# A change to a kernel

A Trainium2 kernel in raw Bass. Each change is traced through the code before it is run; then its result is given, and at the end why.

## The inputs

From the reference program:

~~~python
D_MODEL = 1024
BATCH = 1
SEQ = 2048
DEPTH = 1
D_MIX = D_MODEL
DN_WIDTH = D_MIX // 2
DN_HEADS = 4
DN_HEAD_DIM = DN_WIDTH // DN_HEADS
DN_CONV = 4
DN_CHUNK = 64
CF_WIDTH = D_MIX - DN_WIDTH
CF_KERNEL = 31
IN_COLS = 4 * DN_WIDTH + 2 * DN_HEADS + 2 * CF_WIDTH
N_GROUPS = 8
EXPERTS_PER_GROUP = 8
N_EXPERTS = N_GROUPS * EXPERTS_PER_GROUP
TOP_K = 2
D_EXPERT = D_MODEL // 2
MOE_BLOCK = 128
EPS = 1e-6
N_MOD = 6
kernel_name = "hybrid_deltanet_conformer_hmoe_block"
F32 = jnp.float32
_drawn_inputs = setup_inputs
def setup_inputs(seed: int = 0) -> dict:
    key = jax.random.key(seed)
    ks = jax.random.split(key, 32)
    L, D = DEPTH, D_MODEL
    nrm = lambda k, shape, s: jax.random.normal(k, shape, F32) * s
    gain = lambda k, shape: 1.0 + 0.02 * jax.random.normal(k, shape, F32)
    dt = jnp.exp(jax.random.uniform(ks[7], (L, DN_HEADS), F32) * (math.log(0.1) - math.log(1e-3)) + math.log(1e-3))
    return {
        "x": nrm(ks[0], (BATCH, SEQ, D), 1.0),
        "c": nrm(ks[1], (BATCH, D), 1.0),
        "w_ada": nrm(ks[2], (L, D, N_MOD * D), 0.5 * D ** -0.5),
        "b_ada": nrm(ks[3], (L, N_MOD * D), 0.02),
        "norm_pre_mix": gain(ks[4], (L, D)),
        "norm_post_mix": gain(ks[5], (L, D)),
        "w_in": nrm(ks[6], (L, D, IN_COLS), D ** -0.5),
        "dn_conv_w": nrm(ks[8], (L, DN_CONV, 3 * DN_WIDTH), DN_CONV ** -0.5),
        "dn_a_log": jnp.log(jax.random.uniform(ks[9], (L, DN_HEADS), F32, 1.0, 16.0)),
        "dn_dt_bias": dt + jnp.log(-jnp.expm1(-dt)),
        "dn_norm_w": gain(ks[10], (L, DN_HEAD_DIM)),
        "cf_pw1_b": nrm(ks[11], (L, 2 * CF_WIDTH), 0.02),
        "cf_dw_w": nrm(ks[12], (L, CF_KERNEL, CF_WIDTH), CF_KERNEL ** -0.5),
        "cf_dw_b": nrm(ks[13], (L, CF_WIDTH), 0.02),
        "cf_ln_w": gain(ks[14], (L, CF_WIDTH)),
        "cf_ln_b": nrm(ks[15], (L, CF_WIDTH), 0.02),
        "w_out": nrm(ks[16], (L, D_MIX, D), D_MIX ** -0.5),
        "norm_pre_ffn": gain(ks[17], (L, D)),
        "norm_post_ffn": gain(ks[18], (L, D)),
        "w_router_group": nrm(ks[19], (L, D, N_GROUPS), D ** -0.5),
        "b_router_group": nrm(ks[20], (L, N_GROUPS), 0.01),
        "w_router_expert": nrm(ks[21], (L, D, N_EXPERTS), D ** -0.5),
        "b_router_expert": nrm(ks[22], (L, N_EXPERTS), 0.01),
        "w_gate": nrm(ks[23], (L, N_EXPERTS, D, D_EXPERT), D ** -0.5),
        "w_up": nrm(ks[24], (L, N_EXPERTS, D, D_EXPERT), D ** -0.5),
        "w_down": nrm(ks[25], (L, N_EXPERTS, D_EXPERT, D), D_EXPERT ** -0.5),
    }
def setup_inputs(seed=0):
    import zlib
    import numpy as np
    out = dict(_drawn_inputs(seed))
    spreads = {}
    factors = {'cf_ln_b': 2.693, 'norm_post_ffn': 8.0, 'b_router_expert': 2.887}
    for name, (base, spread) in spreads.items():
        noise = np.random.default_rng([zlib.crc32(name.encode()), seed]).standard_normal(out[name].shape)
        drawn = base * np.exp(spread * noise) if base else spread * noise
        out[name] = __import__('jax').numpy.asarray(drawn.astype(out[name].dtype))
    for name, factor in factors.items():
        out[name] = (out[name] * factor).astype(out[name].dtype)
    return out
~~~

## The kernel

This version passes the check below. Parts that the changes do not touch are left out, as marked.

~~~python
from contextlib import ExitStack
import numpy as np
import concourse.bass as bass
from concourse import mybir
from concourse.alu_op_type import AluOpType as ALU
P = 128
SEQ, D = 2048, 1024
NCH = SEQ // P
KD = D // P
HEADS, HD = 4, 128
DNW = HEADS * HD
CFW = D - DNW
# ... lines 13 to 20 left out
NE = NG * EPG
NR = NG + NE
DE = 512
KE = DE // P
EPS = 1e-6
# ... lines 26 to 44 stand in the diff
ACT = mybir.ActivationFunctionType
AXX = mybir.AxisListType.X
CH_C, CH_NPRE, CH_NFFN = 0, KD, 2 * KD
CH_DNW = 3 * KD
CH_CFB = CH_DNW + QKVG * DNT
# ... lines 50 to 53 left out
C_ID, C_UI, C_US, C_LS, C_ONE, C_LV = 0, 1, 2, 3, 4, 5
# ... lines 55 to 64 left out
def rows(side):
    return slice(side * BK, side * BK + BK)
def placed(src, dst):
    seen, at = {}, {}
    for h, half in BLOCKS:
# ... lines 70 to 77 left out
def over_cols(ap, n):
    return ap.unsqueeze(2).to_broadcast([ap.shape[0], ap.shape[1], n])
def over_heads(ap, n):
    return ap.unsqueeze(1).to_broadcast([ap.shape[0], n, ap.shape[1]])
def build_mixer(nc, t, dram):
    sems = []
    with ExitStack() as own:
        def sb(name, shape, dt=F32):
            return own.enter_context(nc.sbuf_tensor(name, shape, dt))
        def sem(name):
            sems.append(nc.alloc_semaphore(name))
            return sems[-1]
        xin = sb("xin", [P, D])
        junk = sb("junk", [P, D], BF16)
        hT = sb("hT", [P, KD, P])
# ... lines 93 to 137 left out
        def ps(name, shape):
            return own.enter_context(nc.psum_tensor(name, shape, F32))
        wide = ps("wide_ps", [P, D])
# ... lines 141 to 150 left out
        (x_loaded, x_ss, x_var, x_rstd, xn_ready, xnT_ps, hT_ready) = map(sem, (
            "x_loaded", "x_ss", "x_var", "x_rstd", "xn_ready", "xnT_ps", "hT_ready"))
        (cfa_ps, cfb_ps, q_ps, k_ps, v_ps, z_ps) = map(sem, (
            "cfa_ps", "cfb_ps", "q_ps", "k_ps", "v_ps", "z_ps"))
        (cfa_evac, cfb_evac, q_evac, k_evac, v_evac, z_evac) = map(sem, (
            "cfa_evac", "cfb_evac", "q_evac", "k_evac", "v_evac", "z_evac"))
        halo_dn, halo_cf, glu_done, cf_tap, dn_tap, z_ready = map(sem, (
            "halo_dn", "halo_cf", "glu_done", "cf_tap", "dn_tap", "z_ready"))
        (ba_biased, ba_neg, ba_exp, ba_ln, beta_den, softplus, g_ready, gU_ready, dec_ps, gates_ps,
         dec_exp, gates_exp, EU_masked, EU_ready) = map(sem, (
            "ba_biased", "ba_neg", "ba_exp", "ba_ln", "beta_den", "softplus", "g_ready", "gU_ready",
            "dec_ps", "gates_ps", "dec_exp", "gates_exp", "EU_masked", "EU_ready"))
        (qkv_act, qk_sq, kr_ps, vr_ps, ssq_ps, ssn_ready, ssk_ready, ssk_eps, k_copied, kdec_ready,
         k_scale, sqk_ready, vs_ready, kk_ps, attn_ps, KT_ready, attnT_ready) = map(sem, (
            "qkv_act", "qk_sq", "k_rows_ps", "v_rows_ps", "ssq_ps", "ssn_ready", "ssk_ready", "ssk_eps",
            "k_copied", "kdec_ready", "k_scale", "sqk_ready", "vs_ready", "kk_ps", "attn_ps", "KT_ready", "attnT_ready"))
        (mask_done, n0_ready, t0_ps, t0_ready, p_ps, q_ready, nt_ps, nt_ready, p6_ps, p6_ready, n6_ps,
         m_ready) = map(sem, (
            "mask_done", "n0_ready", "t0_ps", "t0_ready", "p_ps", "q_ready_", "nt_ps", "nt_ready", "p6_ps",
            "p6_ready", "n6_ps", "m_ready"))
        (kS_ps, eS_ready, x_ready, oS_ps, vn_ps, vn_ready, oa_ps, dS_ps, S_decayed, S_ready, o_step, o_ss, o_rs,
         o_gated, oT_ps, oT_ready) = map(sem, (
            "kS_ps", "eS_ready", "xv_ready", "oS_ps", "vn_ps", "vn_ready", "oa_ps", "dS_ps", "S_decayed", "S_ready",
            "o_step", "o_ss", "o_rs", "o_gated", "oT_ps", "oT_ready"))
        csum_half, csum_ready, vsum_half, vsum_ready = map(sem, (
            "channel_sum_half", "channel_sum", "square_sum_half", "square_sum"))
        (mean_ps, xc_ready, xc_sq, var_ps, lnr_var, lnr_ready, lnd_ready, lnr_ps, cfn_ready, cf_ready) = map(sem, (
            "mean_ps", "xc_ready", "xc_sq", "var_ps", "lnr_var", "lnr_ready", "lnd_ready", "lnr_ps", "cfn_ready",
            "cf_ready"))
        (xr_loaded, mix_ps, mix_ss, mix_var, mix_rstd, mix_normed, x1_ready, x1_ss, x1_var, x1_rstd,
         h2n_ready, x1_out, h2n_out, h2T_ps, h2T_ready, lg_ps, lg_ready, lg_out, o_den, consts_set) = map(sem, (
# ... lines 182 to 184 left out
        masks_set, inverse_step = sem("masks_set"), sem("inverse_step")
        params_in, rows_in, g1_in, wr_in, bias_cleared, bias_in, adab_in, adab_ps, adab_set, c_silu, selc_set, decay_exp = map(sem, (
            "params_in", "rows_in", "g1_in", "w_r_in", "bias_cleared", "bias_in", "ada_bias_in", "ada_bias_ps", "ada_bias_set", "c_silu", "tile_rows_set", "decay_exp"))
        wa_in = [sem(f"w_ada_in{n}") for n in range(ADA_FIRST)]
        win_in = [sem(f"w_in_in{n}") for n in range(6)]
        wout_in = [sem("w_out_in0"), sem("w_out_in1")]
        ada_ps, part_read, sum_ps, sum_read, g2_out, params_set = map(sem, (
# ... lines 192 to 209 left out
        def _(sp):
# ... lines 211 to 232 left out
            sp.dma_start(t.cst[:], dram["cst"]).then_inc(params_in, 16)
# ... lines 234 to 236 left out
            for n, (first, last) in enumerate(WIN_PARTS):
# ... lines 238 to 242 left out
                sp.dma_start(t.win[:, :, first:last], dram["w_in"][:, :, first:last]).then_inc(win_in[n], 16)
# ... lines 244 to 262 left out
        def _(pe):
# ... lines 264 to 313 left out
            def project_z(j, part):
                if isinstance(j, int) and j == 0:
                    pe.wait_ge(win_in[5], 16)
                pe.wait_ge((k_evac, v_evac)[part], j + 1)
# ... lines 318 to 322 left out
            def decays(j):
                pe.wait_ge(gU_ready, j + 1)
                pe.wait_ge(oT_ready, j)
                pe.matmul(b7[:], t.cst[:, C_LS, :], gU[:], start=True, stop=True).then_inc(dec_ps, 1)
                pe.matmul(m_gate[:, 0:4], t.cst[:, C_UI, :], g4, start=True, stop=True)
                pe.matmul(m_gate[:, 4:8], t.cst[:, C_ONE, :], g4, start=True, stop=True).then_inc(gates_ps, 1)
# ... lines 329 to 343 left out
            def ln_mean(i):
                pe.wait_ge(csum_ready, i + 1)
                pe.wait_ge(ssn_ready, i + 1)
                pe.matmul(m_mean, t.cst[:, C_ONE, :], csum, start=True, stop=True).then_inc(mean_ps, 1)
            def ln_var(i):
                pe.wait_ge(vsum_ready, i + 1)
                pe.matmul(m_var, lnsq[:, 0, :], t.cst[:, C_ONE, 0:1], start=True, stop=True).then_inc(var_ps, 1)
            def ln_spread(i):
                pe.wait_ge(lnd_ready, i + 1)
                pe.matmul(m_lnr, t.cst[:, C_ONE, :], lnd, start=True, stop=True).then_inc(lnr_ps, 1)
# ... lines 354 to 572 left out
        def _(act):
# ... lines 574 to 690 left out
            def mix_squares(i):
                act.wait_ge(mix_ps, i + 1)
                act.activation(junk[:], wide[:], ACT.Square, accum_out=ss1).then_inc(mix_ss, 1)
# ... lines 694 to 756 left out
            def row(a, n):
# ... lines 758 to 762 left out
            act.dma_start(t.gaterow[:], row(R_ALOG, 2 * HEADS)).then_inc(rows_in, 16)
            act.dma_start(t.dnn[:], row(R_DNN, HD)).then_inc(rows_in, 16)
            act.dma_start(t.rbias[:], row(R_RB, NR)).then_inc(rows_in, 16)
# ... lines 766 to 780 left out
            act.dma_start(t.G1[:], row(R_NPM, D)).then_inc(g1_in, 16)
# ... lines 782 to 807 left out
        def _(pool):
            def rsqrt_row(src, mid, dst, after, var, done, j):
                pool.wait_ge(after, j + 1)
# ... lines 811 to 825 left out
            def front_EU(j):
                pool.wait_ge(dec_exp, j + 1)
                pool.tensor_tensor(EU[:], EU[:], over_heads(t.cst[:, C_UI, :], HEADS), ALU.mult).then_inc(EU_masked, 1)
# ... lines 829 to 868 left out
            def first_n(i):
                pool.wait_ge(mask_done, i * (INV + 1) + 1)
                pool.wait_ge(nt_ps, i * INV)
                pool.tensor_tensor(NT[:, :, 0:2 * BK].rearrange("p b (s c) -> p b s c", s=2),
                                   identb.unsqueeze(1).unsqueeze(1).to_broadcast([P, 2, 2, BK]),
                                   AT[0][:].rearrange("p (b s) c -> p b s c", s=2), ALU.subtract).then_inc(n0_ready, 1)
            def ln_rstd(i):
# ... lines 876 to 879 left out
                pool.tensor_tensor(lnd, ident, lnr[:].to_broadcast([P, P]), ALU.mult).then_inc(lnd_ready, 1)
# ... lines 881 to 940 left out
        def _(dve):
# ... lines 942 to 1045 left out
            def state_values(i):
# ... lines 1047 to 1053 left out
                dve.tensor_tensor(xv[:], xv[:], eS[:], ALU.subtract).then_inc(x_ready, 1)
# ... lines 1055 to 1058 left out
            def level_q(i, l):
# ... lines 1060 to 1065 left out
                dve.tensor_tensor(Q[:].rearrange("p (b s) c -> p b s c", s=2),
                                  identb.unsqueeze(1).unsqueeze(1).to_broadcast([P, 2, 2, BK]), src,
                                  ALU.subtract).then_inc(q_ready, 1)
            def output(i):
# ... lines 1070 to 1079 left out
                dve.tensor_reduce(oss, o2[:], AXX, ALU.add).then_inc(o_ss, 1)
# ... lines 1081 to 1086 left out
            def post(i):
# ... lines 1088 to 1090 left out
                dve.scalar_tensor_tensor(h2n[:], wide[:], rs1, t.G1[:], ALU.mult, ALU.mult).then_inc(mix_normed, 1)
# ... lines 1092 to 1102 left out
            o2_ready, o_scaled, scale_biased = sem("o2_ready"), sem("o_scaled"), sem("scale_biased")
            def ada_read(n):
# ... lines 1105 to 1114 left out
                elif m == 2:
                    dve.wait_ge(g1_in, 16)
                    part = t.G1[:, 512 * u:512 * u + 512]
# ... lines 1118 to 1186 left out
            dve.tensor_reduce(selc[:], ident[:, 0:P:PT], AXX, ALU.add).then_inc(selc_set, 1)
# ... lines 1188 to 1190 left out
            dve.tensor_copy(t.cst[rows(1), C_LV + LEVELS - 1, 0:BK], t.cst[rows(1), C_ID, BK:P]).then_inc(masks_set, 1)
# ... lines 1192 to 1198 left out
            dve.tensor_scalar(t.dnn[:], t.dnn[:], float(HD) ** 0.5, None, ALU.mult)
# ... lines 1200 to 1226 left out
            with dve.Fori(1, NCH - 2) as i:
# ... lines 1228 to 1236 left out
def weights_of(dram, m, expert):
    w = dram[MATS[m]][bass.ds(expert, 1)]
    return w.rearrange("o (p k) f -> p (o k f)", p=P)
def load_long(eng, r, dram, m, expert, u):
    dst = r.longdn[u][:] if m == 2 else r.longgu[u][:, m * KD:(m + 1) * KD, :]
    eng.dma_start(dst.rearrange("p k f -> p (k f)"), weights_of(dram, m, expert)).then_inc(r.long_in[m][u], 16)
def load_short(sp, r, dram, m, expert, v):
    dst = r.shortdn[:, v] if m == 2 else r.shortgu[:, v, m * KD:(m + 1) * KD, :]
    sp.dma_start(dst.rearrange("p k f -> p (k f)"), weights_of(dram, m, expert)).then_inc(r.short_in[m], 16)
def long_expert(eng, r, a):
    return eng.value_load(r.info[0:1, bass.ds(a, 1)], min_val=0, max_val=NE - 1)
def short_expert(sp, r, j):
    return sp.value_load(r.info[0:1, bass.ds(j + LONG, 1)], min_val=0, max_val=NE - 1)
def build_routing(nc, r, t, dram):
    with ExitStack() as own:
        def sb(name, shape, dt=F32):
            return own.enter_context(nc.sbuf_tensor(name, shape, dt))
        def sem(name):
            return t.ctx.enter_context(nc.semaphore(name))
        lg = sb("lg_all", [P, NCH, NR])
        ids0 = sb("ids0", [P, NCH, 2], I32)
        io8 = sb("io8", [P, 2, NG])
        iop = sb("iop", [P, 1])
# ... lines 1260 to 1291 stand in the diff
            sp.dma_start(lg[:], dram["lg"].rearrange("t p e -> p t e")).then_inc(loaded, 16)
            sp.dma_start(ids0[:], dram["ids"]).then_inc(loaded, 16)
            sp.dma_start(io8[:], dram["io8"]).then_inc(loaded, 16)
            sp.dma_start(iop[:], dram["iop"]).then_inc(loaded, 16)
            sp.dma_start(rkc[:], dram["rkc"]).then_inc(loaded, 16)
            sp.wait_ge(info_ready, 1)
            long, short = long_expert(sp, r, 0), short_expert(sp, r, 0)
            for m in range(3):
                load_long(sp, r, dram, m, long, 0)
                load_short(sp, r, dram, m, short, 0)
            short = short_expert(sp, r, 1)
            sp.wait_ge(r.x_in, 16)
            for m in range(3):
                sp.wait_ge(r.short_in[m], 16)
                load_short(sp, r, dram, m, short, 1)
        @block.gpsimd
        def _(pool):
            pool.memset(r.xg[:], 0.0).then_inc(r.cleared, 1)
            pool.wait_ge(where_ready, 1)
            for n in range(2 * NCH):
                pool.tensor_scalar(stepoh[:, n, :], srow[:], stepf[:, n // NCH, n % NCH:n % NCH + 1], None,
# ... lines 1313 to 1317 left out
            pool.indirect_dma_start(out=r.xg[:], out_offset=None, in_=dram["h2"],
                                    in_offset=bass.IndirectOffsetOnAxis(ap=r.gcol[:], axis=0),
                                    bounds_check=SEQ - 1, oob_is_err=False).then_inc(r.x_in, 16)
# ... lines 1321 to 1328 left out
        def _(pe):
# ... lines 1330 to 1332 left out
            pe.matmul(cn, t.cst[:, C_ONE, :], tot[:], start=True, stop=True)
            pe.matmul(ccol, tot[:], t.cst[:, C_ONE, 0:1], start=True, stop=True).then_inc(rank_ps, 1)
            for half in range(2):
                c = slice(half * 512, half * 512 + 512)
                pe.matmul(rk[:, c], t.cst[:, C_US, :], mmv[:, c], start=True, stop=False)
# ... lines 1338 to 1348 stand in the diff
                pe.wait_ge(row_made, n + 1)
                pe.wait_ge(step_made, n + 1)
                mm = pe.matmul(tb[:, 0:STEPS + 2], rowoh[:, n, :], stepoh[:, n, :], start=(n == 0), stop=(n == 2 * NCH - 1))
            mm.then_inc(table_ps, 1)
        @block.vector
        def _(dve):
            count = [0]
            def then(ins):
# ... lines 1357 to 1362 stand in the diff
                then(dve.tensor_reduce(ix[:], eq[:], AXX, ALU.min))
# ... lines 1364 to 1380 stand in the diff
            then(dve.tensor_reduce(gm[:], G, AXX, ALU.max))
            dve.tensor_tensor(ge[:], G, over_cols(gm[:], NG), ALU.subtract).then_inc(shifted, 1)
            onehot(G, gm[:], ohg[:])
            ohg4 = ohg[:].unsqueeze(3).to_broadcast([P, NCH, NG, EPG])
            then(dve.tensor_tensor(V[:], E, ohg4, ALU.mult))
            then(dve.tensor_reduce(sel[:], V[:].rearrange("p t g e -> p t e g"), AXX, ALU.add))
            then(dve.tensor_reduce(m1[:], sel[:], AXX, ALU.max))
            onehot(sel[:], m1[:], oh1[:])
            then(dve.scalar_tensor_tensor(sel2[:], oh1[:], -1e30, sel[:], ALU.mult, ALU.add))
            then(dve.tensor_reduce(m2[:], sel2[:], AXX, ALU.max))
            onehot(sel2[:], m2[:], oh2[:])
            dve.tensor_tensor(ew[:], m2[:], m1[:], ALU.subtract).then_inc(need_e2, 1)
            then(dve.tensor_tensor(M1[:], ohg4, oh1[:].unsqueeze(2).to_broadcast([P, NCH, NG, EPG]), ALU.mult))
            then(dve.tensor_tensor(M2[:], ohg4, oh2[:].unsqueeze(2).to_broadcast([P, NCH, NG, EPG]), ALU.mult))
            then(dve.tensor_tensor(MM[:], M1[:], M2[:], ALU.add))
            for n in range(1, NCH):
                then(dve.tensor_tensor(CC[:, n], CC[:, n - 1], MM[:, n - 1], ALU.add))
            dve.tensor_tensor(tot[:].rearrange("p (g e) -> p g e", g=NG), CC[:, NCH - 1], MM[:, NCH - 1],
                              ALU.add).then_inc(m_ready, 1)
# ... lines 1400 to 1434 stand in the diff
            v3 = V[:].rearrange("p t g e -> p t (g e)")
            then(dve.tensor_tensor(v3, rk[:].rearrange("p (t e) -> p t e", t=NCH), over_heads(base[:], NCH), ALU.add))
            for k, M in enumerate((M1, M2)):
# ... lines 1438 to 1450 stand in the diff
                dve.tensor_scalar(rowoh[:, n, :], rowio[:], rowf[:, n // NCH, at], idf[:, n // NCH, at], ALU.is_equal,
                                  ALU.mult).then_inc(row_made, 1)
            dve.wait_ge(gexp, 1)
            then(dve.tensor_reduce(gs[:], ge[:], AXX, ALU.add))
            dve.wait_ge(e2, 1)
# ... lines 1456 to 1462 stand in the diff
            dve.tensor_scalar(r.tok[:].bitcast(I32), r.ids[:].bitcast(I32), 1, None,
                              ALU.logical_shift_right).then_inc(ready, 1)
            dve.wait_ge(ready, 1)
def build_experts(nc, r, t, dram):
    with ExitStack() as own:
        def sb(name, shape, dt=F32):
            return own.enter_context(nc.sbuf_tensor(name, shape, dt))
        def sem(name):
            return t.ctx.enter_context(nc.semaphore(name))
        xg, xT = r.xg, sb("xT", [P, KD, P])
        hs, hT = sb("hid", [P, DE]), sb("hidT", [P, KE, P])
        y = sb("y", [P, D])
        gcol, scol = r.gcol, sb("scatter_rows", [P, 1], U32)
        gate, up = (own.enter_context(nc.psum_tensor(n, [P, DE], F32)) for n in ("gate_ps", "up_ps"))
        xp = [own.enter_context(nc.psum_tensor(f"xT{n}_ps", [P, 4, P], F32)) for n in range(2)]
        hp = own.enter_context(nc.psum_tensor("hidT_ps", [P, KE, P], F32))
        yp = [own.enter_context(nc.psum_tensor(f"y{n}_ps", [P, 512], F32)) for n in range(2)]
        cleared, gcol_set, x_in = r.cleared, r.gcol_set, r.x_in
        (scol_set, y_out, xT_ps, xT_ready, gate_done, up_done, silu_done, hid_ready,
         hidT_done, hidT_ready, y0_done, y1_done, y0_ready, y1_ready) = map(sem, (
            "scatter_rows_set", "y_out", "xT_done", "xT_ready", "gate_done",
            "up_done", "silu_done", "hid_ready", "hidT_done", "hidT_ready", "y0_done", "y1_done", "y0_ready",
# ... lines 1485 to 1518 stand in the diff
            def gather(s):
                pool.wait_ge(x_in, 16 * s)
                pool.wait_ge(xT_ps, 2 * s)
                pool.tensor_copy(gcol[:], r.tok[:, bass.ds(s, 1)]).then_inc(gcol_set, 1)
                pool.wait_ge(gcol_set, s + 1)
                pool.wait_ge(cleared, 1)
                pool.indirect_dma_start(out=xg[:], out_offset=None, in_=dram["h2"],
                                        in_offset=bass.IndirectOffsetOnAxis(ap=gcol[:], axis=0),
                                        bounds_check=s + (SEQ - 1), oob_is_err=False).then_inc(x_in, 16)
            def scatter(s):
                pool.wait_ge(y_out, 16 * s)
                pool.tensor_copy(scol[:], r.ids[:, bass.ds(s, 1)]).then_inc(scol_set, 1)
# ... lines 1531 to 1534 left out
                pool.indirect_dma_start(out=dram["y"], out_offset=bass.IndirectOffsetOnAxis(ap=scol[:], axis=0),
                                        in_=y[:], in_offset=None,
                                        bounds_check=s + (2 * SEQ - 1), oob_is_err=False).then_inc(y_out, 16)
            gather(1)
            with pool.Fori(0, steps) as s:
# ... lines 1540 to 1544 left out
        def _(pe):
# ... lines 1546 to 1550 left out
                for k in range(4 * half, 4 * half + 4):
                    mm = pe.transpose(xp[half][:, k % 4, :], xv[:, k, :], ident)
                mm.then_inc(xT_ps, 1)
            def gate_up(s, u, v, m):
                out, before, done = ((gate, silu_done, gate_done), (up, hid_ready, up_done))[m]
# ... lines 1556 to 1564 stand in the diff
            def hid_transposes(s):
                pe.wait_ge(hid_ready, s + 1)
                pe.wait_ge(hidT_ready, s)
                hv = hs[:].rearrange("p (q k) -> p k q", k=KE)
                for k in range(KE):
                    mm = pe.transpose(hp[:, k, :], hv[:, k, :], ident)
                mm.then_inc(hidT_done, 1)
            def down(s, u, v, half):
# ... lines 1573 to 1581 stand in the diff
            x_transposes(0, 0)
            x_transposes(0, 1)
            def landed(m, i, u, j):
                pe.wait_ge(r.long_in[m][u], 16 * (i + 1))
                pe.wait_ge(r.short_in[m], 16 * (j + 1))
            with pe.Fori(0, LONG // 2) as i:
# ... lines 1588 to 1594 stand in the diff
                        landed(1, i, u, j)
                        gate_up(s, u, v, 1)
                        x_transposes(s + 1, 0)
                        hid_transposes(s)
                        x_transposes(s + 1, 1)
# ... lines 1600 to 1603 left out
        def _(act):
            def x_evac(s):
                act.wait_ge(xT_ps, 2 * (s + 1))
                act.wait_ge(up_done, s)
                for k in range(KD):
                    ins = act.activation(xT[:, k, :], xp[k // 4][:, k % 4, :], ACT.Identity,
                                         bias=t.B2[:, k:k + 1], scale=t.A2[:, k:k + 1])
                ins.then_inc(xT_ready, 1)
            def silu(s):
                act.wait_ge(gate_done, s + 1)
                act.wait_ge(hidT_done, s)
                act.activation(hs[:], gate[:], ACT.Silu).then_inc(silu_done, 1)
            def hid_evac(s):
# ... lines 1617 to 1644 stand in the diff
        @block.vector
        def _(dve):
            steps = steps_of(dve)
            with dve.Fori(0, steps) as s:
                dve.wait_ge(up_done, s + 1)
                dve.wait_ge(silu_done, s + 1)
                dve.tensor_tensor(hs[:], hs[:], up[:], ALU.mult).then_inc(hid_ready, 1)
                for half in range(2):
                    dve.wait_ge(y_done[half], s + 1)
                    dve.wait_ge(y_out, 16 * s)
                    dve.tensor_copy(y[:, half * 512:(half + 1) * 512], yp[half][:]).then_inc(y_ready[half], 1)
def build_combine(nc, r, t, dram):
    with ExitStack() as own:
        TILES = 4
        def sb(name, shape, dt=F32):
            return own.enter_context(nc.sbuf_tensor(name, shape, dt))
        def sem(name):
            return t.ctx.enter_context(nc.semaphore(name))
# ... lines 1663 to 1669 left out
        g2_in, g2_scaled, hp_set = sem("g2_in"), sem("g2_scaled"), sem("half_pow_set")
        y_in, x_in, first, moe, ss_done, var_done, rs_done, scaled, added, stored = (four(sem, n) for n in (
# ... lines 1672 to 1678 left out
        def _(sp):
            sp.dma_start(G2[:], dram["g2"].to_broadcast([P, D])).then_inc(g2_in, 16)
            sp.dma_start(npf[:], dram["rows"][:, R_NPF:R_NPF + D].to_broadcast([P, D])).then_inc(g2_in, 16)
            with sp.Fori(0, TURNS) as i:
                for u in range(TILES):
                    sp.wait_ge(moe[u], i)
                    sp.dma_start(yy[u][:], yd[bass.ds(TILES * i + u, 1)].rearrange("o p k d -> (o p) k d")).then_inc(y_in[u], 16)
                    sp.wait_ge(added[u], i)
                    sp.dma_start(xx[u][:], x1d[bass.ds(TILES * i + u, 1)].rearrange("o p d -> (o p) d")).then_inc(x_in[u], 16)
        @block.scalar
        def _(act):
            with act.Fori(0, TURNS) as i:
# ... lines 1691 to 1693 left out
                for u in range(TILES):
                    act.wait_ge(added[u], i + 1)
                    act.dma_start(od[bass.ds(TILES * i + u, 1)].rearrange("o p d -> (o p) d"), oo[u][:]).then_inc(stored[u], 16)
# ... lines 1697 to 1699 left out
        def _(pool):
# ... lines 1701 to 1703 left out
            with pool.Fori(0, TURNS) as i:
# ... lines 1705 to 1731 left out
def build(nc, dram):
    with ExitStack() as ctx:
        def sb(where, name, shape, dt=F32):
            return where.enter_context(nc.sbuf_tensor(name, shape, dt))
        t, r = Tiles(), Tiles()
        t.ctx = ctx
        t.cst = sb(ctx, "cst", [P, C_MATS, P])
# ... lines 1739 to 1751 left out
        r.info = sb(ctx, "info", [1, I_COLS], I32)
        r.wts = sb(ctx, "wts", [P, NCH, 2])
        r.long_in = [[ctx.enter_context(nc.semaphore(f"long_{n}{u}")) for u in range(2)] for n in ("gate", "up", "down")]
        r.short_in = [ctx.enter_context(nc.semaphore(f"short_{n}")) for n in ("gate", "up", "down")]
# ... lines 1756 to 1765 left out
def _constants():
# ... lines 1767 to 1769 left out
    cst = np.stack(mats, axis=1).astype(np.float32)
    pair = np.stack([np.arange(PAIRS // 2), PAIRS - 1 - np.arange(PAIRS // 2)], axis=1).reshape(-1)
    rank_at = (2 * pair[:, None] + np.arange(2)[None, :]).reshape(-1)
    rkc = np.concatenate([np.broadcast_to(NE - 1 - np.arange(NE), (P, NE)), np.broadcast_to(rank_at, (P, NE)),
                          NE - 1 - np.arange(P)[:, None]], axis=1).astype(np.float32)
    io8 = np.broadcast_to(np.stack([np.arange(8), np.arange(8) + 64]), (P, 2, 8)).astype(np.float32)
    iop = np.arange(P, dtype=np.float32)[:, None]
# ... lines 1777 to 1779 left out
def kernel(**inputs):
# ... lines 1781 to 1783 left out
    def cols(v):
# ... lines 1785 to 1800 left out
    arrays, dram = {}, {}
    for n, v in feeds.items():
        v = np.ascontiguousarray(v)
        arrays[f"in_{n}_dram"] = v
        dram[n] = nc.dram_tensor(f"in_{n}_dram", v.shape, mybir.dt.from_np(v.dtype), kind="ExternalInput").ap()
    for n, shape, dt in (("x1", (SEQ, D), F32), ("h2", (SEQ, D), F32), ("y", (2 * SEQ, D), F32),
                         ("lg", (NCH, P, NR), F32), ("g2", (1, D), F32), ("table", (P * (STEPS + 2), 1), U32)):
        dram[n] = nc.dram_tensor(f"{n}_dram", shape, dt, kind=SCRATCH).ap()
    dram["out"] = nc.dram_tensor("out_0_dram", (1, SEQ, D), F32, kind="ExternalOutput").ap()
# ... lines 1810 to 1812 left out
~~~

## The check

Each version is built for the chip and then run in the instruction-level simulator with its race detector on. The run must end, and the outputs must be finite and agree with the reference within bounds. A version can fail by a data race, a semaphore race, a deadlock, NaN or inf, wrong values, a read of memory that it has not written, or a refusal by the build. The simulator fills memory that was never written with NaN and refuses most reads of bytes that still belong to an earlier tile. The race detector takes semaphore waits and drains, with what follows from them, as order. Queue order serves between TensorE's matmuls and transposes, except in the row-tile case below; on another engine it does not order a compute instruction's write after an earlier compute instruction's read, whatever the distance. It also counts as data races, when nothing orders them, two engines on one PSUM bank and 32-partition quadrant, reads included; two matmuls from different row tiles of one tiling mode into one bank and quadrant; and two Pool instructions in which different Q7 cores both read or both write the same 16 partitions, the cores being counted from each operand's start partition. A wait on an engine's compute instruction covers its earlier compute instructions. Most reads of SBUF or PSUM bytes last written under another tensor's name are refused, padding included.

## Change 1, to the kernel above

~~~diff
--- before.py
+++ after.py
@@ -26,19 +26,23 @@
 ROOT_D = float(D) ** 0.5
 HB = P // 2
 PAIRS = NE // 2
-LONG = 20
-STEPS = 2 * SEQ // HB + PAIRS
-SHORT = NE - LONG
-I_START = NE
+GROUPS, EACH = 11, 4
+FULL = 9
+LONG, SHORT = 2 * GROUPS, EACH * GROUPS
+POS = LONG + SHORT
+SHORTS = [j for j in range(SHORT) if j < EACH * FULL or j % EACH != EACH - 1]
+QB = P // 4
+STEPS = 2 * SEQ // HB + GROUPS + len(SHORTS) - GROUPS
+I_START = POS
 I_SHORT = I_START + LONG + 1
-I_STEP = I_SHORT + SHORT + 1
-I_LAST = I_STEP + STEPS + 1
-I_COLS = I_LAST + LONG
+I_STEP = I_SHORT + SHORT
+I_COLS = I_STEP + STEPS + 1
 INV = LEVELS - 2
 ADA = 6 * D // 512
 ADA_FIRST = 4
 PT = 32
-SIDE = 1 << 13
+RANK_BITS, STEP_BITS, WIDTH_BITS = 11, 7, 2
+AT_STEP, AT_WIDTH, AT_ROW = 1 << RANK_BITS, 1 << (RANK_BITS + STEP_BITS), 1 << (RANK_BITS + STEP_BITS + WIDTH_BITS)
 FREE_ROW = 1 << 14
 SCRATCH = "Internal"
 F32, BF16, I32, U32 = mybir.dt.float32, mybir.dt.bfloat16, mybir.dt.int32, mybir.dt.uint32
@@ -1260,32 +1264,33 @@
         gm, gs, m1, m2, ix, ew = (sb(n, [P, NCH]) for n in ("gm", "gs", "m1", "m2", "ix", "ew"))
         ge, eq, ohg, sel, oh1, oh2, sel2 = (sb(n, [P, NCH, NG]) for n in ("ge", "eq", "ohg", "sel", "oh1", "oh2", "sel2"))
         M1, M2, MM, CC, V = (sb(n, [P, NCH, NG, EPG]) for n in ("M1", "M2", "MM", "CC", "V"))
-        tot, keyrow, cmp_, perm, base_of, diag, base = (
-            sb(n, [P, NE]) for n in ("tot", "keyrow", "cmp", "perm", "base_of", "base_diag", "base"))
+        tot, keyrow, cmp_, diag, base = (sb(n, [P, NE]) for n in ("tot", "keyrow", "cmp", "base_diag", "base"))
+        perm, base_of, rank_at, widths, recips, least, lane_of, nbs, from_one = (sb(n, [P, POS]) for n in (
+            "perm", "base_of", "rank_at", "widths", "reciprocals", "least_blocks", "lane_of", "blocks_at", "begin_at"))
+        nbi = sb("blocks_int", [P, POS], I32)
         rkc = sb("rank_consts", [P, 2 * NE + 1])
-        keycol, rankcol, nbcol, basecol = (sb(n, [P, 1]) for n in ("keycol", "rankcol", "nbcol", "basecol"))
-        nbi = sb("nbi", [P, 1], I32)
-        rank_at, srow = sb("rank_at", [P, NE]), sb("step_row", [P, STEPS + 2])
-        nbs = sb("blocks_at", [P, NE])
-        starts, starts1 = sb("starts", [P, LONG + 1]), sb("starts1", [P, NE - LONG + 1])
-        vcol = sb("first_step", [P, 1])
+        keycol, rankcol, ncol, basecol, begun = (sb(n, [P, 1]) for n in ("keycol", "rankcol", "ncol", "basecol", "shorts_begun"))
+        srow = sb("step_row", [P, STEPS + 2])
+        starts, most = sb("starts", [P, LONG + 1]), sb("steps_at", [P, GROUPS, 2])
+        absent, early = sb("absent", [P, SHORT]), sb("begun_by", [P, SHORT])
         dk2, rowf, stepf, idf = (sb(n, [P, 2, NCH]) for n in ("dest_rank", "row_of", "step_of", "id_of"))
         rowio = sb("row_numbers", [P, P])
         rowoh, stepoh = sb("row_onehot", [P, 2 * NCH, P]), sb("step_onehot", [P, 2 * NCH, STEPS + 2])
-        free = sb("free_rows", [P, STEPS + 2])
-        after = sb("after_first", [P, STEPS + 1])
-        di, rowi, stepi = (sb(n, [P, 2, NCH], I32) for n in ("di", "rowi", "stepi"))
+        free = srow
+        di, ranki, stepi, widthi, rowi, blocki = (sb(n, [P, 2, NCH], I32) for n in ("di", "rank_in", "first_step", "width_in", "first_row", "block_in"))
+        spare = eq[:].rearrange("p t g -> p (t g)")
+        part, done_rows = (spare[:, n * 2 * NCH:(n + 1) * 2 * NCH].rearrange("p (k t) -> p k t", k=2) for n in range(2))
         rk = own.enter_context(nc.psum_tensor("rank_ps", [P, NCH * NE], F32))
         ip = own.enter_context(nc.psum_tensor("info_ps", [P, 512], F32))
         cb = own.enter_context(nc.psum_tensor("count_ps", [P, 512], F32))
         tb = own.enter_context(nc.psum_tensor("table_ps", [P, 512], F32))
-        cn, ccol, nbr, basr = cb[:, 0:NE], cb[0:NE, NE:NE + 1], cb[:, 2 * NE:3 * NE], cb[:, 3 * NE:4 * NE]
+        cn, ccol, nr, basr = cb[:, 0:NE], cb[0:NE, NE:NE + 1], cb[:, 2 * NE:2 * NE + POS], cb[:, 4 * NE:5 * NE]
         loaded, step, shifted, gexp, need_e2, e2, m_ready, rank_ps, perm_ready, order_ps, diag_ready, base_ps = map(
             sem, ("route_in", "route_step", "group_shifted", "group_exp", "gap_ready", "gap_exp", "choices_ready",
                   "rank_ps", "perm_ready", "order_ps", "diag_ready", "base_ps"))
         where_ready, row_made, step_made, table_ps = map(sem, ("where_ready", "row_made", "step_made", "table_ps"))
         info_ready, ready = sem("info_ready"), sem("route_ready")
-        after_ready, short_ps = sem("after_ready"), sem("short_ps")
+        begun_ready, short_ps = sem("begun_ready"), sem("short_ps")
         block = own.enter_context(nc.Block())
         @block.sync
         def _(sp):
@@ -1338,11 +1343,11 @@
                 mm = pe.matmul(rk[:, c], t.cst[:, C_ONE, :], ccv[:, c], start=False, stop=True)
             mm.then_inc(rank_ps, 1)
             pe.wait_ge(perm_ready, 1)
-            pe.matmul(nbr, nbcol[0:NE, :].to_broadcast([NE, P]), perm[0:NE, :], start=True, stop=True)
-            pe.matmul(ip[0:1, 0:NE], iop[0:NE, :], perm[0:NE, :], start=True, stop=True).then_inc(order_ps, 1)
-            pe.wait_ge(after_ready, 1)
+            pe.matmul(nr, ncol[0:NE, :].to_broadcast([NE, P]), perm[0:NE, :], start=True, stop=True)
+            pe.matmul(ip[0:1, 0:POS], iop[0:NE, :], perm[0:NE, :], start=True, stop=True).then_inc(order_ps, 1)
+            pe.wait_ge(begun_ready, 1)
             pe.wait_ge(info_ready, 1)
-            pe.matmul(ip[0:1, NE:NE + STEPS + 1], t.cst[0:NE, C_ONE, 0:1], after[0:NE, :], start=True, stop=True).then_inc(short_ps, 1)
+            pe.matmul(ip[0:1, POS:POS + STEPS + 1], begun[:], t.cst[:, C_ID, 0:STEPS + 1], start=True, stop=True).then_inc(short_ps, 1)
             pe.wait_ge(diag_ready, 1)
             pe.matmul(basr, t.cst[0:NE, C_ONE, :], diag[0:NE, :], start=True, stop=True).then_inc(base_ps, 1)
             for n in range(2 * NCH):
@@ -1357,6 +1362,9 @@
                 count[0] += 1
                 ins.then_inc(step, 1)
                 dve.wait_ge(step, count[0])
+            def in_groups(row):
+                return (row[:, 0:LONG].rearrange("p (g n) -> p g n", n=2),
+                        row[:, LONG:].rearrange("p (g n) -> p g n", n=EACH))
             def onehot(values, top, out):
                 then(dve.tensor_tensor(eq[:], values, over_cols(top, NG), ALU.is_equal))
                 then(dve.scalar_tensor_tensor(eq[:], eq[:], -64.0, over_heads(io8[:, 1, :], NCH), ALU.mult, ALU.add))
@@ -1364,17 +1372,31 @@
                 then(dve.tensor_tensor(out, over_heads(io8[:, 0, :], NCH), over_cols(ix[:], NG), ALU.is_equal))
             ones = t.cst[:, C_ONE, :]
             dve.memset(starts[:, 0:1], 0.0)
-            dve.memset(starts1[:, 0:1], 0.0)
             dve.memset(srow[:, 0:1], 0.0)
             dve.memset(CC[:, 0], 0.0)
             dve.tensor_tensor_scan(srow[:, 1:], ones[:, 0:STEPS + 1], ones[:, 0:STEPS + 1], 0.0, ALU.mult, ALU.add)
-            then(dve.tensor_tensor_scan(rowio[:], ones, ones, 0.0, ALU.mult, ALU.add))
+            dve.tensor_tensor_scan(rowio[:], ones, ones, -1.0, ALU.mult, ALU.add)
+            dve.memset(rank_at[:], -1.0)
+            for row, (narrow, half, wide) in ((widths, (QB, HB, P - QB)), (recips, (128.0, 64.0, 128.0 / 3)), (least, (1.0, 1.0, 1.0)),
+                                              (lane_of, (AT_WIDTH, 2 * AT_WIDTH, 3 * AT_WIDTH + AT_ROW))):
+                long, short = in_groups(row)
+                dve.memset(long[:, :, 0], float(wide))
+                dve.memset(long[:, :, 1], float(half) + (2.0 * AT_ROW if row is lane_of else 0.0))
+                dve.memset(short[:, :, 0], float(narrow))
+                dve.memset(short[:, :, 1:], float(half))
+            then(dve.memset(absent[:], 0.0))
+            then(dve.memset(in_groups(least)[1][:, FULL:, EACH - 1], 0.0))
+            dve.memset(absent[:].rearrange("p (g n) -> p g n", n=EACH)[:, FULL:, EACH - 1], -float(AT_STEP))
             dve.wait_ge(loaded, 80)
-            ra = rank_at[:, 0:LONG].rearrange("p (i t) -> p i t", t=2)
-            H = LONG // 2
-            dve.tensor_scalar(rank_at[:, LONG:], rkc[:, LONG:NE], -1.0, float(NE - 1), ALU.mult, ALU.add)
-            dve.tensor_scalar(ra[:, :, 0], rkc[:, 0:H], -1.0, float(NE - 1), ALU.mult, ALU.add)
-            dve.tensor_scalar(ra[:, :, 1], rkc[:, 0:H], float(LONG - NE), None, ALU.add)
+            long, short = in_groups(rank_at)
+            dve.tensor_scalar(long[:, :, 0], rkc[:, 0:GROUPS], -1.0, float(NE - 1 + GROUPS), ALU.mult, ALU.add)
+            dve.tensor_scalar(long[:, :, 1], rkc[:, 0:GROUPS], -1.0, float(NE - 1), ALU.mult, ALU.add)
+            dve.tensor_copy(short[:, :, 0], rkc[:, 0:GROUPS])
+            whole, rest = LONG + (EACH - 1) * FULL, LONG + len(SHORTS) - GROUPS
+            dve.tensor_scalar(short[:, 0:FULL, 1:], rkc[:, LONG:whole].rearrange("p (g n) -> p g n", n=EACH - 1), -1.0,
+                              float(NE - 1), ALU.mult, ALU.add)
+            dve.tensor_scalar(short[:, FULL:, 1:EACH - 1], rkc[:, whole:rest].rearrange("p (g n) -> p g n", n=EACH - 2), -1.0,
+                              float(NE - 1), ALU.mult, ALU.add)
             then(dve.tensor_scalar(idf[:].rearrange("p k t -> p t k"), ids0[:], 1.0, None, ALU.add))
             G = lg[:, :, 0:NG]
             E = lg[:, :, NG:NR].rearrange("p t (g e) -> p t g e", g=NG)
@@ -1400,35 +1422,42 @@
             dve.wait_ge(rank_ps, 1)
             then(dve.scalar_tensor_tensor(keyrow[:], cn, float(NE), rkc[:, 0:NE], ALU.mult, ALU.add))
             then(dve.scalar_tensor_tensor(keycol[0:NE, :], ccol, float(NE), rkc[0:NE, 2 * NE:], ALU.mult, ALU.add))
-            then(dve.tensor_scalar(nbi[0:NE, :], ccol, float(HB - 1), None, ALU.add))
-            then(dve.tensor_scalar(nbi[0:NE, :], nbi[0:NE, :], 6, None, ALU.logical_shift_right))
-            then(dve.tensor_copy(nbcol[0:NE, :], nbi[0:NE, :]))
+            then(dve.tensor_copy(ncol[0:NE, :], ccol))
             then(dve.tensor_scalar(cmp_[0:NE, :], keyrow[0:NE, :], keycol[0:NE, :], None, ALU.is_gt))
             then(dve.tensor_reduce(rankcol[0:NE, :], cmp_[0:NE, :], AXX, ALU.add))
             dve.tensor_scalar(perm[0:NE, :], rank_at[0:NE, :], rankcol[0:NE, :], None,
                               ALU.is_equal).then_inc(perm_ready, 1)
             dve.wait_ge(order_ps, 1)
             dve.wait_ge(perm_ready, 1)
-            dve.tensor_copy(r.info[0:1, 0:NE], ip[0:1, 0:NE]).then_inc(info_ready, 1)
-            then(dve.tensor_scalar(nbs[:], nbr, 1.0, None, ALU.max))
-            then(dve.tensor_tensor_scan(starts[:, 1:], t.cst[:, C_ONE, 0:LONG], nbs[:, 0:LONG], 0.0, ALU.mult, ALU.add))
-            then(dve.tensor_tensor_scan(starts1[:, 1:], t.cst[:, C_ONE, 0:SHORT], nbs[:, LONG:], 0.0, ALU.mult, ALU.add))
+            dve.tensor_copy(r.info[0:1, 0:POS], ip[0:1, 0:POS]).then_inc(info_ready, 1)
+            then(dve.tensor_tensor(from_one[:], nr, widths[:], ALU.add))
+            then(dve.scalar_tensor_tensor(nbi[:], from_one[:], -0.5, recips[:], ALU.add, ALU.mult))
+            then(dve.tensor_scalar(nbi[:], nbi[:], 12, None, ALU.logical_shift_right))
+            then(dve.tensor_tensor(nbs[:], nbi[:], least[:], ALU.max))
+            nbl, nbsh = in_groups(nbs)
+            dve.tensor_tensor(most[:, :, 0], nbl[:, :, 0], nbsh[:, :, 0], ALU.max)
+            then(dve.tensor_reduce(most[:, :, 1], nbsh[:, :, 1:], AXX, ALU.add))
+            then(dve.tensor_tensor(most[:, :, 1], most[:, :, 1], nbl[:, :, 1], ALU.max))
+            then(dve.tensor_tensor_scan(starts[:, 1:], t.cst[:, C_ONE, 0:LONG], most[:].rearrange("p g n -> p (g n)"), 0.0,
+                                        ALU.mult, ALU.add))
+            begin_long, begin = in_groups(from_one)
+            started = starts[:, 0:LONG].rearrange("p (g n) -> p g n", n=2)
+            dve.tensor_copy(from_one[:, 0:LONG], starts[:, 0:LONG])
+            then(dve.tensor_copy(begin[:, :, 0:2], started))
+            then(dve.tensor_tensor(begin[:, :, 2], begin[:, :, 1], nbsh[:, :, 1], ALU.add))
+            then(dve.tensor_tensor(begin[:, :, 3], begin[:, :, 2], nbsh[:, :, 2], ALU.add))
             bo = base_of[0:NE, :]
-            then(dve.tensor_scalar(bo[:, 0:LONG], starts[0:NE, 0:LONG], float(HB), float(SIDE), ALU.mult, ALU.add))
-            then(dve.tensor_scalar(bo[:, LONG:], starts1[0:NE, 0:SHORT], float(HB), None, ALU.mult))
+            then(dve.scalar_tensor_tensor(bo, from_one[0:NE, :], float(AT_STEP), lane_of[0:NE, :], ALU.mult, ALU.add))
             then(dve.tensor_tensor(bo, bo, perm[0:NE, :], ALU.mult))
             then(dve.tensor_reduce(basecol[0:NE, :], bo, AXX, ALU.add))
-            then(dve.tensor_scalar(vcol[0:NE, :], basecol[0:NE, :], 1.0 / HB, None, ALU.mult))
-            dve.tensor_scalar(after[0:NE, :], srow[0:NE, 0:STEPS + 1], vcol[0:NE, :], None,
-                              ALU.is_ge).then_inc(after_ready, 1)
             dve.tensor_scalar(diag[0:NE, :], t.cst[0:NE, C_ID, 0:NE], basecol[0:NE, :], None,
                               ALU.mult).then_inc(diag_ready, 1)
-            then(dve.tensor_tensor(starts[:, LONG:], starts[:, LONG:], starts1[:, SHORT:], ALU.max))
+            then(dve.scalar_tensor_tensor(early[:], from_one[:, LONG:], iop[:], absent[:], ALU.subtract, ALU.is_le))
+            dve.tensor_reduce(begun[:], early[:], AXX, ALU.add).then_inc(begun_ready, 1)
             dve.tensor_copy(r.info[0:1, I_START:I_SHORT], starts[0:1, :]).then_inc(info_ready, 1)
-            dve.tensor_copy(r.info[0:1, I_SHORT:I_STEP], starts1[0:1, :]).then_inc(info_ready, 1)
-            dve.tensor_scalar(r.info[0:1, I_LAST:], starts[0:1, 1:], -1.0, None, ALU.add).then_inc(info_ready, 1)
+            dve.tensor_copy(r.info[0:1, I_SHORT:I_STEP], from_one[0:1, LONG:]).then_inc(info_ready, 1)
             dve.wait_ge(short_ps, 1)
-            dve.tensor_scalar(r.info[0:1, I_STEP:I_LAST], ip[0:1, NE:NE + STEPS + 1], -1.0, None, ALU.add).then_inc(info_ready, 1)
+            dve.tensor_scalar(r.info[0:1, I_STEP:I_STEP + STEPS + 1], ip[0:1, POS:POS + STEPS + 1], -1.0, None, ALU.add).then_inc(info_ready, 1)
             dve.wait_ge(base_ps, 1)
             then(dve.tensor_copy(base[:], basr))
             dve.wait_ge(rank_ps, 2)
@@ -1438,13 +1467,18 @@
                 then(dve.tensor_tensor(M[:], M[:], V[:], ALU.mult))
                 then(dve.tensor_reduce(dk2[:, k, :], M[:].rearrange("p t g e -> p t (g e)"), AXX, ALU.add))
             then(dve.tensor_copy(di[:], dk2[:]))
-            then(dve.tensor_scalar(stepi[:], di[:], SIDE - 1, None, ALU.bitwise_and))
-            then(dve.tensor_scalar(stepi[:], stepi[:], 6, None, ALU.logical_shift_right))
-            then(dve.tensor_copy(stepf[:], stepi[:]))
-            then(dve.tensor_scalar(rowi[:], di[:], HB - 1, None, ALU.bitwise_and))
-            then(dve.tensor_scalar(di[:], di[:], 13, None, ALU.logical_shift_right))
-            then(dve.scalar_tensor_tensor(rowi[:], di[:], float(HB), rowi[:], ALU.mult, ALU.add))
-            dve.tensor_scalar(rowf[:], rowi[:], 1.0, None, ALU.add).then_inc(where_ready, 1)
+            dve.tensor_scalar(stepi[:], di[:], RANK_BITS, (1 << STEP_BITS) - 1, ALU.logical_shift_right, ALU.bitwise_and)
+            dve.tensor_scalar(widthi[:], di[:], RANK_BITS + STEP_BITS, (1 << WIDTH_BITS) - 1, ALU.logical_shift_right, ALU.bitwise_and)
+            dve.tensor_scalar(rowi[:], di[:], RANK_BITS + STEP_BITS + WIDTH_BITS, None, ALU.logical_shift_right)
+            then(dve.tensor_scalar(ranki[:], di[:], AT_STEP - 1, None, ALU.bitwise_and))
+            then(dve.reciprocal(part, widthi[:]))
+            then(dve.scalar_tensor_tensor(part, ranki[:], 0.5, part, ALU.add, ALU.mult))
+            then(dve.tensor_scalar(blocki[:], part, float((1 << 12) // QB), None, ALU.mult))
+            then(dve.tensor_scalar(blocki[:], blocki[:], 12, None, ALU.logical_shift_right))
+            dve.tensor_tensor(stepf[:], stepi[:], blocki[:], ALU.add)
+            then(dve.tensor_tensor(done_rows, blocki[:], widthi[:], ALU.mult))
+            then(dve.tensor_tensor(done_rows, rowi[:], done_rows, ALU.subtract))
+            dve.scalar_tensor_tensor(rowf[:], done_rows, float(QB), ranki[:], ALU.mult, ALU.add).then_inc(where_ready, 1)
             dve.wait_ge(where_ready, 1)
             for n in range(2 * NCH):
                 at = slice(n % NCH, n % NCH + 1)
@@ -1456,7 +1490,7 @@
             then(dve.scalar_tensor_tensor(gs[:], ew[:], 1.0, gs[:], ALU.add, ALU.mult))
             then(dve.reciprocal(r.wts[:, :, 0], gs[:]))
             then(dve.tensor_tensor(r.wts[:, :, 1], r.wts[:, :, 0], ew[:], ALU.mult))
-            dve.wait_ge(info_ready, 5)
+            dve.wait_ge(info_ready, 4)
             dve.wait_ge(table_ps, 1)
             then(dve.tensor_scalar(free[:], tb[:, 0:STEPS + 2], 0.0, float(FREE_ROW + 1), ALU.is_equal, ALU.mult))
             then(dve.scalar_tensor_tensor(r.ids[:].bitcast(I32), tb[:, 0:STEPS + 2], -1.0, free[:], ALU.add, ALU.add))
@@ -1485,34 +1519,32 @@
             "y1_ready"))
         y_done, y_ready = (y0_done, y1_done), (y0_ready, y1_ready)
         ident = t.cst[:, C_ID, :]
-        short_side, long_side = slice(0, HB), slice(HB, P)
+        SIDES = ((slice(0, QB), (slice(QB, HB), slice(HB, P))), (slice(0, HB), (slice(HB, P),)))
         def start_of(eng, a):
             return eng.value_load(r.info[0:1, bass.ds(a + I_START, 1)], min_val=0, max_val=STEPS)
         def end_of(eng, a):
             return eng.value_load(r.info[0:1, bass.ds(a + (I_START + 1), 1)], min_val=1, max_val=STEPS)
-        def last_of(eng, a):
-            return eng.value_load(r.info[0:1, bass.ds(a + I_LAST, 1)], min_val=0, max_val=STEPS - 1)
         def steps_of(eng):
             return eng.value_load(r.info[0:1, I_START + LONG:I_START + LONG + 1], min_val=LONG, max_val=STEPS)
         block = own.enter_context(nc.Block())
         @block.sync
         def _(sp):
             freed = (gate_done, up_done, y1_done)
-            def short_behind(j, v):
-                end = sp.value_load(r.info[0:1, bass.ds(j + (I_SHORT + 1), 1)], min_val=1, max_val=STEPS)
-                short = short_expert(sp, r, j + 2)
+            def short_behind(n, following, behind, v):
+                end = sp.value_load(r.info[0:1, bass.ds(following + I_SHORT, 1)], min_val=1, max_val=STEPS)
+                short = short_expert(sp, r, behind)
                 for m in range(3):
-                    sp.wait_ge(r.short_in[m], 16 * (j + 2))
+                    sp.wait_ge(r.short_in[m], 16 * (n + 2))
                     sp.wait_ge(freed[m], end)
                     load_short(sp, r, dram, m, short, v)
-            long = long_expert(sp, r, 1)
+            regular = EACH * FULL // 2 - 1
+            with sp.Fori(0, regular) as i:
+                for v in range(2):
+                    short_behind(2 * i + v, 2 * i + v + 1, 2 * i + v + 2, v)
+            for n in range(2 * regular, len(SHORTS) - 2):
+                short_behind(n, SHORTS[n + 1], SHORTS[n + 2], n % 2)
             for m in range(3):
-                load_long(sp, r, dram, m, long, 1)
-            with sp.Fori(0, SHORT // 2 - 1) as i:
-                for v in range(2):
-                    short_behind(2 * i + v, v)
-            for m in range(3):
-                sp.wait_ge(r.short_in[m], 16 * SHORT)
+                sp.wait_ge(r.short_in[m], 16 * len(SHORTS))
         @block.gpsimd
         def _(pool):
             steps = steps_of(pool)
@@ -1556,9 +1588,10 @@
                 if m == 0:
                     pe.wait_ge(xT_ready, s + 1)
                 pe.wait_ge(before, s)
+                short_side, long_sides = SIDES[u]
                 for k in range(KD):
-                    pe.matmul(out[long_side, :], xT[:, k, long_side], r.longgu[u][:, m * KD + k, :],
-                              start=(k == 0), stop=(k == KD - 1))
+                    for side in long_sides:
+                        pe.matmul(out[side, :], xT[:, k, side], r.longgu[u][:, m * KD + k, :], start=(k == 0), stop=(k == KD - 1))
                     w = r.shortgu[:, bass.ds(v, 1), m * KD + k, :].rearrange("p o f -> p (o f)")
                     mm = pe.matmul(out[short_side, :], xT[:, k, short_side], w, start=(k == 0), stop=(k == KD - 1))
                 mm.then_inc(done, 1)
@@ -1573,9 +1606,10 @@
                 pe.wait_ge(hidT_ready, s + 1)
                 pe.wait_ge(y_ready[half], s)
                 cols = slice(half * 512, (half + 1) * 512)
+                short_side, long_sides = SIDES[u]
                 for k in range(KE):
-                    pe.matmul(yp[half][long_side, :], hT[:, k, long_side], r.longdn[u][:, k, cols],
-                              start=(k == 0), stop=(k == KE - 1))
+                    for side in long_sides:
+                        pe.matmul(yp[half][side, :], hT[:, k, side], r.longdn[u][:, k, cols], start=(k == 0), stop=(k == KE - 1))
                     w = r.shortdn[:, bass.ds(v, 1), k, cols].rearrange("p o f -> p (o f)")
                     mm = pe.matmul(yp[half][short_side, :], hT[:, k, short_side], w, start=(k == 0), stop=(k == KE - 1))
                 mm.then_inc(y_done[half], 1)
@@ -1588,7 +1622,7 @@
                 for u in range(2):
                     first, end = start_of(pe, 2 * i + u), end_of(pe, 2 * i + u)
                     with pe.Fori(first, end) as s:
-                        j = pe.value_load(r.info[0:1, bass.ds(s + I_STEP, 1)], min_val=0, max_val=SHORT - 1)
+                        j = pe.value_load(r.info[0:1, bass.ds(s + I_STEP, 1)], min_val=0, max_val=len(SHORTS) - 1)
                         v = j % 2
                         landed(0, i, u, j)
                         gate_up(s, u, v, 0)
@@ -1617,28 +1651,26 @@
                 act.wait_ge(hidT_done, s + 1)
                 act.wait_ge(y1_done, s)
                 act.copy(hT[:], hp[:]).then_inc(hidT_ready, 1)
-            def long_behind(i, u):
-                last = last_of(act, 2 * i + u)
-                with act.Fori(start_of(act, 2 * i + u), last) as s:
+            def steps_of_expert(i, u):
+                with act.Fori(start_of(act, 2 * i + u), end_of(act, 2 * i + u)) as s:
                     silu(s)
                     hid_evac(s)
                     x_evac(s + 1)
-                long = long_expert(act, r, 2 * i + u + 2)
-                silu(last)
+            def long_behind(i, u):
+                end, long = end_of(act, 2 * i + u), long_expert(act, r, 2 * i + u + 2)
+                act.wait_ge(gate_done, end)
                 load_long(act, r, dram, 0, long, u)
-                hid_evac(last)
-                x_evac(last + 1)
+                act.wait_ge(up_done, end)
                 load_long(act, r, dram, 1, long, u)
-                act.wait_ge(y1_done, last + 1)
+                act.wait_ge(y1_done, end)
                 load_long(act, r, dram, 2, long, u)
             x_evac(0)
             with act.Fori(0, LONG // 2 - 1) as i:
-                long_behind(i, 0)
-                long_behind(i, 1)
-            with act.Fori(start_of(act, LONG - 2), steps_of(act)) as s:
-                silu(s)
-                hid_evac(s)
-                x_evac(s + 1)
+                for u in range(2):
+                    steps_of_expert(i, u)
+                    long_behind(i, u)
+            for u in range(2):
+                steps_of_expert(LONG // 2 - 1, u)
             for u in range(2):
                 for m in range(3):
                     act.wait_ge(r.long_in[m][u], 16 * (LONG // 2))
~~~

### Trace

1. The hunks in order.
 - Constants: LONG becomes 22, SHORT 44 with 42 real entries in SHORTS, POS 66, STEPS 64+11+42-11 = 106. I_LAST goes, and the lane code is packed in bits 11/7/2.
 - Routing buffers: [P, POS] rows, `begun`, `early`, `absent` and `most` are added. `free` aliases `srow`, and `part`/`done_rows` alias `eq`. `nr` takes columns 128:194 of `cb`, `basr` 256:320.
 - Routing PE: `nr` and `ip[0:1, 0:66]` now take 66 positions, and `ip[0:1, 66:173]` now uses `begun`.
 - DVE set-up: width, reciprocal, least, lane and rank rows.
 - DVE after ranks: block counts, starts, bases, info.
 - DVE decode: step, width, row and rank, then `rowf`, `stepf`.
 - `info_ready` wait goes from 5 to 4.
 - Experts SP: the first load for long slot 1 is removed and the short loop is rewritten.
 - Experts PE: `SIDES[u]` splits the PSUM partitions; `j` is bounded by 41.
 - Experts ACT: `steps_of_expert` and `long_behind` are separated.

2. Do the ranks cover 0..63 once? `rkc[:, g]` is 63-g. Long even gets -(63-g)+74 = 11+g, so 11..21; long odd gets g, so 0..10; short 0 gets 63-g, so 63..53. `whole` is 22+27 = 49 and `rest` is 22+42-11 = 53, so the others take 22..48 and 49..52. That makes 11+11+11+27+4 = 64. The two absent positions keep -1.0 and match nobody. The covering is complete.

3. Do DVE writes without a wait collide? `memset(rank_at)` and the row memsets precede `then(dve.memset(absent[:], 0.0))`, whose wait covers them. The zero memset of `least` comes after that wait. The -2048 memset of `absent` follows two waits. The three writes into `long`/`short` touch disjoint columns. `most[:, :, 0]` is unwaited but lies before a `then`. `from_one[:, 0:LONG]` is likewise covered. Each later reader has a `then` before it.

4. Do the aliases hold? `eq` is last used by `onehot`, long before `part`; 64 of its 128 columns are taken, in two disjoint halves. `free[:]` overwrites `srow` after `table_ps`. PE issues that after `step_made` reached 32, and the Pool's reads of `srow` produce those increments. Both close.

5. Is the arithmetic of block counts sound? A narrow expert with n = 0 gives 31.5*128 = 4032, shifted to 0, and `least` makes 1. With n = 33 it gives 64.5*128 = 8256, shifted to 2. A half lane with n = 64 gives 127.5*64 = 8160, shifted to 1. An absent entry gives 0. The largest code is 2*2^20 + 2*2^18 + 106*2048 + rank, below 2^24, so fp32 keeps it exact. Step fits in 7 bits.

6. Does the `begun` matmul fit? `early` compares `from_one - p` with 0 or -2048, so partition p of `begun` counts the shorts started by step p. `begun` is [128,1] as the stationary operand, and the identity's first 107 columns move; the output is [1,107]. All 128 partitions of `nr`, `iop` and `absent` are written. PE waits for `begun_ready` and `info_ready` 1 before writing the bank the DVE had read.
   `info_ready` gets one increment each for order, starts, shorts and steps, four in all, matching the new wait.

7. Is `SIDES` legal? u=0 writes partitions 0:32, 32:64 and 64:128; u=1 writes 0:64 and 64:128. These are whole quadrants. The Trainium skill's PSUM page states that `first_mm` clears the bank only in the quadrants written, so the groups do not clear each other. Every one has its own start and stop. All use the full K=128, so there are no different row tiles.

8. Do the short loads count up? Routing loads entries 0 and 1. `regular` is 4*9//2-1 = 17, so the Fori issues n = 0..33, then the Python loop issues n = 34..39. That is 2+34+6 = 42 loads, and the last wait is 16*42. For n = 34, `SHORTS[35]` = 35 and `SHORTS[36]` = 36; for n = 37, `SHORTS[38]` = 38 and `SHORTS[39]` = 40. The skipping is right.

9. Who loads the long slots? Routing issues `load_long(sp, r, dram, m, long, 0)` for expert 0 alone. The old Experts SP block had `long = long_expert(sp, r, 1)` and `load_long(sp, r, dram, m, long, 1)`. Both lines are removed. The added SP lines call only `load_short` and wait on `short_in`. Does ACT take the duty over? Its printed body starts with `x_evac(0)`, then for i = 0: `steps_of_expert(0, 0)`, `long_behind(0, 0)` (expert 2 into slot 0), `steps_of_expert(0, 1)`, `long_behind(0, 1)` (expert 3 into slot 1). No printed line puts expert 1 into slot 1.

10. Count the increments. Old slot 1: one from SP plus i = 0..8 from ACT, 10 loads, equal to LONG//2 = 10. New slot 0: 1+10 = 11, equal to LONG//2 = 11. New slot 1: 0+10 = 10, or 160, while the last waits ask 16*11 = 176. The left-out lines are unchanged, and the old count was already complete without them; no unseen load is needed there.

11. Run it. For i=0, u=0, PE's `landed(0, 0, 0, j)` needs `long_in[0][0]` >= 16, which routing's load supplies. The steps up to `end` run. `long_behind(0, 0)` finds `gate_done` at `end` and issues its loads. PE goes to u=1, first step: `pe.wait_ge(r.long_in[0][1], 16)` with the semaphore at 0. ACT enters `steps_of_expert(0, 1)` and its `silu(s)` waits `gate_done >= s + 1`, which only that PE step can raise. The first increment of `long_in[0][1]` stands behind it, in `long_behind(0, 1)`. This is a cycle on every schedule. At least one step exists for u=1, since `least` is 1 on long entries.

12. Could another failure come earlier? ACT's reload of slot 0 waits for `gate_done`, `up_done` and `y1_done` at `end`, so PE's reads of each matrix are done. The printed routing changes showed no race or unwritten read. The forecast is a stop at the first step of long expert 1, PE and ACT waiting on each other, with Pool, SP and DVE behind them. It is certain on the printed lines; the remaining doubt is a load hidden in a left-out line.

Verdict before the run: it deadlocks (chance of passing: 4 in 100).

### Result

The version deadlocked.

~~~text
DeadlockException: Deadlock detected!
simulate(): machine quiescent with 5 timeline(s) still parked — deadlock:
  Core 0: PE waits for ACT, ACT waits for PE.
  The program has branches, so an instruction said to be still to come may never run.
  Core 0: PE is stuck at I-6948 (FusedRegOps, just before kernel.py:1594): long_gate1 (Sem101) is 0 and must be >= 16. ACT I-6415 (DMACopy, kernel.py:1246) would add 16, but comes 24 instructions after I-6365, where ACT is stuck.
  Core 0: ACT is stuck at I-6365 (EventSemaphore, just before kernel.py:1649): gate_done (Sem136) is 1 and must be >= 2. PE I-5760 (Matmult, kernel.py:1596) adds 1 on each pass of its loop, and PE is stuck in that loop at I-6948; 1 more instruction would add to it.
  Core 0: SP is stuck at I-6885 (FusedRegOps, just before kernel.py:1249): gate_done (Sem136) is 1 and must be >= 2. PE I-5760 (Matmult, kernel.py:1596) adds 1 on each pass of its loop, and PE is stuck in that loop at I-6948; 1 more instruction would add to it.
  Core 0: PL is stuck at I-6906 (FusedRegOps, just before kernel.py:1554): xT_done (Sem134) is 4 and must be >= 6. PE I-5845 (Matmult, kernel.py:1584) adds 1 on each pass of its loop, and PE is stuck in that loop at I-6948; 3 more instructions would add to it.
  Core 0: DVE is stuck at I-6541 (EventSemaphore, just before kernel.py:1683): up_done (Sem137) is 1 and must be >= 2. PE I-5835 (Matmult, kernel.py:1596) adds 1 on each pass of its loop, and PE is stuck in that loop at I-6948; 1 more instruction would add to it.
~~~

## Trying a fix

Steps 9 and 11 found this fault. PE needs `long_gate1` at 16 but finds 0, and ACT's only coming increment stands 24 instructions behind its wait for `gate_done` 2. A repair must load expert 1 into slot 1 from SP, ahead of the short loads.

~~~diff
--- before.py
+++ after.py
@@ -1538,4 +1538,7 @@
                     sp.wait_ge(freed[m], end)
                     load_short(sp, r, dram, m, short, v)
+            long = long_expert(sp, r, 1)
+            for m in range(3):
+                load_long(sp, r, dram, m, long, 1)
             regular = EACH * FULL // 2 - 1
             with sp.Fori(0, regular) as i:
~~~

SP issues the three loads before its first wait on `freed`, so PE's wait for 16 is met without ACT. Slot 1 then gets 1+10 = 11 loads, the 176 that the last waits ask. ACT's later loads follow PE's use of the slot, so neither the bytes nor the counts race. The risk is a second fault behind the deadlock: the rewritten short loop past its first passes, or values never yet compared. The recounted ranks, widths and 42 short loads weigh for a pass. Chance of passing: 88 in 100.

The patched version passed the check.

The patch cures the fault: PE and ACT pass the first step of long expert 1 and the outputs agree, though it was not run on a chip. It puts back only the first loads of slot 1 that the change had removed, and adds no wait. The try's "A repair must load expert 1 into slot 1 from SP" is too strong: `load_long` on ACT ahead of `steps_of_expert(0, 0)` would also break the cycle. That place was not tried.

## Why change 1 failed

The rule comes from the code and the message: the first fill of a slot must not stand behind work that needs it. Before the change, SP's own unconditional load of slot 1 kept ACT out of the cycle. The cycle uses only ordinary semaphore waits, and the Trainium skill's page on debugging hangs names unsatisfiable waits as a cause of hangs, so a chip would hang too (not run).

The trace in hindsight. The trace's forecast was right, and by the real cause. Steps 9 to 11 decided it. The message bears out the missing first fill and the cycle; the totals of 160 and 176 come from the code alone. One count is false. Step 3 says "The three writes into `long`/`short` touch disjoint columns"; after `dve.wait_ge(loaded, 80)` the diff has five, two into `long` and three into `short`, and they are disjoint. Step 4 rested partly on left-out lines, since the Pool instruction that raises `step_made` is not printed in full. The semaphore still at 0, with ACT's load the only increment that the message names, settles the doubt at the end of step 12; step 10's inference that no unseen load is needed in the total rests on the count alone. The patched version's pass agrees with what steps 2 to 8 concluded.

To carry over. When a change rearranges loads over double-buffered slots, list for each slot who issues its first fill, and compare its total fills with the last wait; then check that no first fill stands behind work that needs it.
